# A change to a kernel

A Trainium2 kernel in Tile. Each change is traced through the code before it is run; then its result is given, and at the end why.

## The inputs

From the reference program:

~~~python
D_MODEL = 1024
BATCH = 1
SEQ = 2048
DEPTH = 1
N_META = 16
D_SSM = D_MODEL // 2
D_POOL = D_MODEL - D_SSM
SSM_GROUP = 16
SSM_GROUPS = D_SSM // SSM_GROUP
SSM_STATE = 64
POOL_WINDOWS = (2, 4, 8, 16)
POOL_GROUPS = len(POOL_WINDOWS)
POOL_GROUP_DIM = D_POOL // POOL_GROUPS
D_FF = ((8 * D_MODEL // 3 + 255) // 256) * 256
STEP_MIN = 1e-3
STEP_MAX = 1e-1
EPS = 1e-6
_first_inputs = first_inputs
_narrow_inputs = first_inputs
CHUNK = 64
D_MIX = D_MODEL
D_ATT = D_MIX // 2
N_ATT_HEADS = 8
ATT_HEAD_DIM = D_ATT // N_ATT_HEADS
LEFT_CHUNKS = 8
BAND = (LEFT_CHUNKS + 1) * CHUNK
REL_CLIP = 128
D_GLA_V = D_MIX - D_ATT
N_GLA_HEADS = 4
D_GLA_K = D_GLA_V // 2
GLA_HEAD_K = D_GLA_K // N_GLA_HEADS
GLA_HEAD_V = D_GLA_V // N_GLA_HEADS
GLA_LOW_RANK = 16
GLA_TAU = 16.0
D_PLE = 256
LN_EPS = 1e-5
RMS_EPS = 1e-6
DEEPNORM_ALPHA = (2.0 * DEPTH) ** 0.25
DEEPNORM_BETA = (8.0 * DEPTH) ** -0.25
D_IN_PROJ = 4 * D_ATT + 2 * D_GLA_K + 2 * D_GLA_V + GLA_LOW_RANK
def setup_inputs(seed=0):
    out = dict(first_inputs(seed))
    for name, value in second_inputs(seed + 1).items():
        if name != "x":
            out[name + "_2"] = value
    return out
def setup_inputs(seed=0):
    import zlib
    import numpy as np
    out = dict(_drawn_inputs(seed))
    spreads = {}
    factors = {}
    for name, (base, spread) in spreads.items():
        noise = np.random.default_rng([zlib.crc32(name.encode()), seed]).standard_normal(out[name].shape)
        drawn = base * np.exp(spread * noise) if base else spread * noise
        out[name] = __import__('jax').numpy.asarray(drawn.astype(out[name].dtype))
    for name, factor in factors.items():
        out[name] = (out[name] * factor).astype(out[name].dtype)
    return out
~~~

## The kernel

This version passes the check below. Parts that the changes do not touch are left out, as marked.

~~~python
from contextlib import ExitStack
import concourse.bass as bass
import concourse.tile as tile
from concourse import mybir
F32 = mybir.dt.float32
F32R = mybir.dt.float32r
I32 = mybir.dt.int32
AF = mybir.ActivationFunctionType
ALU = mybir.AluOpType
PSUM = bass.MemoryType.PSUM
D = 1024
KT = 8
S = 2048
# ... lines 14 to 17 left out
NB = 384
T = 8
NCH = L // T
NCR = S // T
# ... lines 22 to 24 left out
NFF = 22
# ... lines 26 to 30 left out
class Build:
# ... lines 32 to 35 left out
    def tt(self, o, x, y, op, eng=None):
        return (eng or self.dve).tensor_tensor(out=o, in0=x, in1=y, op=op)
    def ts(self, o, x, s1, op0, s2=None, op1=None, eng=None):
        kw = {} if op1 is None else {"op1": op1}
        (eng or self.dve).tensor_scalar(out=o, in0=x, scalar1=s1, scalar2=s2, op0=op0, **kw)
    def stt(self, o, x, s, y, op0, op1):
        return self.dve.scalar_tensor_tensor(out=o, in0=x, scalar=s, in1=y, op0=op0, op1=op1)
    def fn(self, o, x, func, **kw):
        return self.act.activation(out=o, in_=x, func=func, **kw)
    def load(self, o, i):
        self.nc.sync.dma_start(out=o, in_=i)
    def store(self, o, i):
        self.nc.scalar.dma_start(out=o, in_=i)
    def rstd(self, p, ps, n, scale, eps, name, bufs=1, keep=None):
        v = (keep or p).tile([128, n], F32, tag=name, name=name, bufs=bufs)
        self.ts(v, ps, scale, ALU.mult, eps, ALU.add)
        return self.rsqrt(p, v, n)
    def rsqrt(self, p, v, n):
# ... lines 54 to 57 left out
        self.stt(t, t, -0.5, v, ALU.mult, ALU.mult)
        self.stt(v, t, 1.5, y, ALU.add, ALU.mult)
        return v
    def load_raw(self, wp, src, shape, keep=None, eng=None):
        if keep is not None and keep is self.fin:
            raw = keep.tile(shape, F32, tag=f"wr{shape[1]}", name="wr", bufs=1)
        else:
            raw = wp.tile(shape, F32, tag="wr", name="wr", bufs=2)
        self.load(raw, src)
        return raw, wp, shape, keep, eng
    def split_w(self, raw, wp, shape, keep=None, eng=None):
        if shape[1] == 2 and not keep:
            t = self.w2.tile([128, 2, 2, 128], F32R, tag="w2", name="w2")
            hi, lo = t[:, 0], t[:, 1]
            self.fn(hi, raw, AF.Copy)
            self.tt(lo, raw, hi.bitcast(F32), ALU.subtract, eng=eng or self.pool)
            return hi, lo
        bufs, n = wp.bufs, ""
        if keep:
            bufs, n = 5, str(shape[1])
        with ExitStack() as ctx:
            if keep is not None and keep is self.fin:
                for i in self.last:
                    ctx.enter_context(self.tc.issue_after(i.ins))
            return self.split_in(raw, keep or wp, shape, bufs, n, eng)
    def split_in(self, raw, p, shape, bufs, n, eng):
        hi = p.tile(shape, F32R, tag="wh" + n, name="wh", bufs=bufs)
        self.fn(hi, raw, AF.Copy)
        lo = p.tile(shape, F32R, tag="wl" + n, name="wl", bufs=bufs)
        self.tt(lo, raw, hi.bitcast(F32), ALU.subtract, eng=eng or self.pool)
        return hi, lo
    def load_w(self, *d, **k):
        return self.split_w(*self.load_raw(*d, **k))
    def weights(self, stage):
        a, sh = self.a, [128, KT, 128]
        if stage == "out":
            for _ in range(3):
                for m in range(8):
# ... lines 96 to 106 stand in the diff
                        yield a[src][m], sh, None, None
                else:
                    for i in range(4):
                        yield a[src][i // 2, i % 2], [128, 4, n], None, None
        def gate(m, keep=None):
            yield a["w_ple_gate_2"][m], sh, keep, self.dve if m % 2 else None
            yield a["w_ple_2"][m], [128, 2, 128], keep, self.dve
        for b in range(4):
            for m in range(8):
                yield a["w_out_2"][m], sh, None, self.dve if m % 2 else None
                if b == 3 and m >= 3:
                    yield from gate(m, self.fin)
            for m in range(8 if b < 3 else 3):
                yield from gate(m)
    def get_w(self, ahead=1):
        def more():
            d = next(self.w_all, None)
            if d is not None:
                self.w_raw.append(self.load_raw(self.wp, *d))
            return bool(self.w_raw)
        while len(self.w_next) < 1 + ahead and (self.w_raw or more()):
            self.w_next.append(self.split_w(*self.w_raw.pop(0)))
        if not self.w_raw:
            more()
        return self.w_next.pop(0)
    def mm3(self, ps, hi, lo, xh, xl, first=True, last=True):
        n = len(hi)
        for k in range(n):
            self.pe.matmul(ps, lhsT=hi[k], rhs=xh[k], start=(first and k == 0), stop=False)
            self.pe.matmul(ps, lhsT=hi[k], rhs=xl[k], start=False, stop=False)
            self.pe.matmul(ps, lhsT=lo[k], rhs=xh[k], start=False, stop=(last and k == n - 1))
    def tree(self, p, sq, n, eng, tag):
        t4 = p.tile([128, 4, n], F32, tag=tag + "4", name="t4")
        eng.tensor_tensor(out=t4, in0=sq[:, 0:4], in1=sq[:, 4:8], op=ALU.add)
        eng.tensor_tensor(out=t4[:, 0:2], in0=t4[:, 0:2], in1=t4[:, 2:4], op=ALU.add)
        t1 = p.tile([128, n], F32, tag=tag + "1", name="t1")
        eng.tensor_tensor(out=t1, in0=t4[:, 0], in1=t4[:, 1], op=ALU.add)
        return t1
    def run(self):
        tc, a = self.tc, self.a
        with ExitStack() as ctx:
# ... lines 148 to 154 stand in the diff
                                    ("gg_d", [512, S], F32), ("gv_d", [S, 528], F32), ("mix_d", [D, S], F32)):
                setattr(self, name, dram.tile(shape, dt, name=name))
            const = self.const = ctx.enter_context(tc.tile_pool(name="const", bufs=1))
            self.vec = {}
            self.phase_mix()
            self.phase_main()
    def setup(self):
        const, a = self.const, self.a
        for names, n in ((("norm2_g", "final_norm_g", "ln_in_g_2", "ln_in_b_2", "ln_g_2", "ln_b_2", "b_ple_gate_2"), KT),
                         (("ssm_norm_g", "pool_norm_g", "gla_norm_g_2"), 4)):
# ... lines 165 to 167 left out
    def phase_mix(self):
        tc, a = self.tc, self.a
        g1 = self.vec["norm1_g"] = self.const.tile([128, KT], F32, name="v_norm1_g")
# ... lines 171 to 180 left out
        with ExitStack() as ctx:
            sp = self.sp = ctx.enter_context(tc.tile_pool(name="ssm", bufs=1))
            psx = self.psx = ctx.enter_context(tc.tile_pool(name="psx", bufs=2, space=PSUM))
            xp = ctx.enter_context(tc.tile_pool(name="xa", bufs=1, side="right"))
            wp = self.wpa = ctx.enter_context(tc.tile_pool(name="wpa", bufs=4, side="right"))
# ... lines 186 to 189 left out
            with tc.tile_pool(name="sst", bufs=1) as self.st_:
                ws = []
                for b in range(NBLK):
                    if b == 0:
                        ws = [self.load_w(wp, a["w_in"][0], [128, KT, 128])]
                    xh, xl = self.mix_load(b, xp)
                    self.mix_square(b, xp)
                    if b == 0:
                        ws += [self.load_w(wp, a["w_in"][m], [128, KT, 128], eng=self.dve) for m in range(1, 4)]
# ... lines 199 to 217 left out
            todo, n, prev = [], 0, None
            for b in range(NBLK):
                xh, xl = self.mix_load(b, xp)
# ... lines 221 to 275 left out
        self.same = self.sr.tile([128, T, 16], F32, name="same", bufs=1)
# ... lines 277 to 282 left out
        ps = self.psx.tile([128, NCR], F32, tag="y", name="yst")
        self.pe.matmul(ps, lhsT=self.same.rearrange("p a b -> p (a b)"), rhs=self.yacc, start=True, stop=True)
# ... lines 285 to 298 left out
    def mix_load(self, b, xp):
# ... lines 300 to 303 left out
        for q in range(4):
            raw = xp.tile([128, 2, NB], F32, tag="xraw", name="xraw", bufs=3)[:, :, 0:n]
            self.load(raw, xv[:, 2 * q:2 * q + 2, t0:t0 + n])
            hi = xp.tile([128, 2, NB], F32R, tag="xh", name="xh", bufs=6)
            lo = xp.tile([128, 2, NB], F32R, tag="xl", name="xl", bufs=6)
            for i in range(2):
                k = 2 * q + i
                h, l_ = hi[:, i, 0:n], lo[:, i, 0:n]
# ... lines 312 to 325 left out
        tiles = self.tiles_of(b)
# ... lines 327 to 331 left out
        ps = psa.tile([128, NB], F32, tag="acc", name="r1_ps")
# ... lines 333 to 338 left out
    def mix_u(self, b, m, w, xh, xl, xp, psa):
        hi, lo = w
        t0, n = BLOCKS[b]
        ps = psa.tile([128, NB], F32, tag="acc", name="acc")[:, 0:n]
# ... lines 343 to 351 left out
    def mix_v(self, i, c, ws, xh, xl, xp, psa):
        n = c.stop - c.start
        ps = psa.tile([128, 512], F32, tag="acc", name="acc")
        for k in range(KT):
            j = 4 * (k % 2)
            hi, lo = (w[:, j:j + 4].rearrange("p a b -> p (a b)") for w in ws[k // 2])
# ... lines 358 to 363 left out
    def mix_pool(self, i, vt, prev, xp, psa):
        ps = psa.tile([128, 4, 128], F32, tag="acc", name="band_ps")
# ... lines 366 to 380 left out
        sq = self.wpa.tile([128, KT, 128], F32, tag="wr", name="vsq", bufs=2)[:, 0:4]
# ... lines 382 to 392 left out
    def ssm_params(self):
        sp, a = self.sp, self.a
        tt, ts, stt = self.tt, self.ts, self.stt
        def pt(name, shape=None):
            return sp.tile(shape or [128, G], F32, name=name)
        def tmp(name, shape=None, bufs=1):
            return self.st_.tile(shape or [128, G], F32, tag="tmp_" + name, name="tmp_" + name, bufs=bufs)
# ... lines 400 to 510 left out
        for _ in range(3):
# ... lines 512 to 566 left out
    def sl(self, name, shape, bufs=2):
# ... lines 568 to 570 left out
        tt, pool, dve = self.tt, self.pool, self.dve
# ... lines 572 to 588 left out
        ps = psx.tile([128, GB, 128], F32, tag="y", name="m1t_ps")
# ... lines 590 to 593 left out
        ps = psx.tile([16, GB, 128], F32, tag="y", name="k_ps")
# ... lines 595 to 625 left out
    def ssm_run(self, bt):
        psx, tt, pool = self.psx, self.tt, self.pool
        def tl(name, shape, bufs=2):
# ... lines 629 to 635 left out
        for g in range(GB):
# ... lines 637 to 663 left out
            sq = self.yacc if gi == 0 else tl("th", [128, NCR])
# ... lines 665 to 670 left out
    def split(self, o_hi, o_lo, x, eng=None):
        self.fn(o_hi, x, AF.Copy)
        self.tt(o_lo, x, o_hi.bitcast(F32), ALU.subtract, eng=eng or self.pool)
    def add_sq(self, s, x, first, eng=None):
        if first:
            self.fn(s, x, AF.Square)
            return
        t = self.tmp("sq", 2)
        self.fn(t, x, AF.Square)
        self.tt(s, s, t, ALU.add, eng=eng or self.pool)
    def total(self, s, psp=None, tag="st", bufs=1):
        if psp is None and self.ffn:
            tag, bufs = "ps", 8
        ps = (psp or self.ps).tile([128, 512], F32, tag=tag, name="st", bufs=bufs)
        hi = self.tp.tile([128, 512], F32R, tag="sq", name="sq", bufs=2)
        self.tot_n += 1
        lo = self.tp.tile([128, 512], F32R, tag="rr" if self.fp is not None and self.tot_n % 2 else "rs_t", name="sl")
        self.fn(hi, s, AF.Copy)
        self.tt(lo, s, hi.bitcast(F32), ALU.subtract)
        self.pe.matmul(ps, lhsT=self.ones_r, rhs=hi, start=True, stop=False)
        self.pe.matmul(ps, lhsT=self.ones_r, rhs=lo, start=False, stop=True)
        return ps
    def phase_main(self):
        tc = self.tc
        self.tot_n, self.credit, self.rate, self.fill, self.todo, self.ev_n = 0, 0.0, 0.0, [], [], 0
        self.bg, self.ffn, self.slot_n, self.r2_todo = [], False, 0, []
        self.fp = self.fin = None
        with ExitStack() as ctx:
            x0 = ctx.enter_context(tc.tile_pool(name="xring0", bufs=16, side="right"))
            self.tp = ctx.enter_context(tc.tile_pool(name="tmp", bufs=1, side="right"))
            self.wp = ctx.enter_context(tc.tile_pool(name="wring", bufs=2, side="right"))
# ... lines 702 to 704 left out
            self.ts(self.g2s, self.vec["ssm_norm_g"], 0.5, ALU.mult)
            self.hb = self.tp.tile([128, KT], F32, name="hb")
            self.ts(self.hb, self.vec["b_ple_gate_2"], 0.5, ALU.mult)
            self.r2, self.acc = {}, {}
            self.w_all, self.w_raw, self.w_next = self.weights("out"), [], []
            with tc.tile_pool(name="ffn", bufs=1) as self.fp:
                self.xr.append(self.fp)
                with tc.tile_pool(name="psf", bufs=8, space=PSUM) as self.ps:
                    self.ffn = True
                    self.w_next.append(self.get_w(0))
                    self.xm = {b: [None] * KT for b in range(4)}
                    for part in (1, 0):
                        ins = [self.mix_in(b, part) for b in (0, 1)]
                        self.bg = ins
                        self.run_bg()
                        if part:
                            start = self.mix_start()
                    self.bg = [self.mix_in(b, part) for b in (2, 3) for part in (1, 0)]
                    self.mix_out((0, 1), start)
                    self.run_bg()
                    self.bg = [self.gu_in(0)]
                    self.mix_out((2,), steps=(4, 6))
# ... lines 727 to 733 stand in the diff
                            self.bg = [self.gu_in(1)]
                        else:
# ... lines 736 to 742 stand in the diff
                    self.ffn = False
                self.xr.pop()
            self.fp = None
            self.w2 = ctx.enter_context(tc.tile_pool(name="w2", bufs=1))
            self.ps_p = ctx.enter_context(tc.tile_pool(name="psp", bufs=2, space=PSUM))
            self.ps_v = ctx.enter_context(tc.tile_pool(name="psv", bufs=2, space=PSUM))
            with tc.tile_pool(name="att", bufs=1) as self.ap_, tc.tile_pool(name="gla", bufs=1) as self.gp, \
                    tc.tile_pool(name="pss", bufs=1, space=PSUM) as self.ps_s, \
                    tc.tile_pool(name="pst", bufs=2, space=PSUM) as self.ps_t:
# ... lines 752 to 757 left out
                self.stage, self.rate = 0, 2.0
                self.proj_half(0, 1, xs)
                xs = self.proj_in(1)
                self.stage, self.rate = 1, 3.0
                self.proj_half(1, 0, xs)
                self.stage = 2
                self.proj_half(1, 1, xs)
                self.stage, self.rate = 3, 2.4
# ... lines 766 to 770 left out
            with tc.tile_pool(name="fin", bufs=1) as self.fin, tc.tile_pool(name="psn", bufs=2, space=PSUM) as self.ps_n:
                self.out_block(3, xin)
    def x1(self, name, at=None):
        if self.ffn and at is None:
# ... lines 775 to 778 left out
        p = self.xr[self.x_n % 36 >= 16 if at is None else at]
        self.x_n += 1
        return p.tile([128, 512], F32R, tag="x", name=name)
    def xtile(self, at=None):
        return self.x1("xh", at), self.x1("xl", at)
    def tmp(self, tag, bufs=1, name=None):
        return self.tp.tile([128, 512], F32, tag=tag, name=name or tag, bufs=bufs)
    def bg_step(self, n=1):
        while n and self.bg:
            if next(self.bg[0], None) is None:
                self.bg.pop(0)
            else:
                n -= 1
    def run_bg(self):
        while self.bg:
            self.bg_step()
    def halves(self, x, f, eng=None):
        self.fn(x[0], f, AF.Copy)
        self.tt(x[1], f, x[0].bitcast(F32), ALU.subtract, eng=eng)
    def mix_in(self, b, part):
# ... lines 799 to 801 left out
        r = self.tmp("s", 2)
# ... lines 803 to 806 left out
        for k in range(4):
            x = self.xtile()
            raw, f = self.tmp("raw", 4), self.tmp("t", 2)
            if part:
                self.load(raw, self.yp_d[k * 128:(k + 1) * 128, t0:t0 + 512])
                self.stt(f, raw, self.vec["pool_norm_g"][:, k:k + 1], r, ALU.mult, ALU.mult)
            else:
                self.load(by_t(raw), self.ys_d[k, :, :, t0 // T:t0 // T + 64].rearrange("t p c -> p t c"))
                self.stt(by_c(f), raw.rearrange("p (t c) -> p c t", t=T), self.g2s[:, k:k + 1],
                         r.rearrange("p (t c) -> p c t", t=T), ALU.mult, ALU.mult)
            self.halves(x, f, self.pool if k % 2 else None)
# ... lines 818 to 820 left out
    def mix_mm(self, ps, w, b, part):
        ks = range(4 * part, 4 * part + 4)
        x = self.xm[b]
        self.mm3(ps, [w[0][:, k] for k in ks], [w[1][:, k] for k in ks], [x[k][0] for k in ks], [x[k][1] for k in ks],
                 first=part == 1, last=part == 0)
    def mix_ps(self):
        return self.ps.tile([128, 512], F32, tag="ps", name="mo", bufs=8)
    def mix_start(self):
        out = []
        for m in range(2):
            w = self.get_w(0 if m else 1)
            pss = [self.mix_ps() for _ in range(2)]
            for i in range(2):
                self.mix_mm(pss[i], w, i, 1)
            out.append((w, pss))
        return out
# ... lines 837 to 843 stand in the diff
                for part in (1, 0)[m < len(start):]:
                    self.mix_mm(pss[i], w, b, part)
                c = slice(b * 512, b * 512 + 512)
                xr, h = self.tmp("raw", 4), self.tmp("t", 2)
                self.load(xr, a["x"][m * 128:(m + 1) * 128, NMETA + c.start:NMETA + c.stop])
                self.tt(h, pss[i], xr, ALU.add)
                self.store(self.h1_d[m * 128:(m + 1) * 128, c], h)
                self.add_sq(ss[i], h, m == 0)
            if m == 2:
                for x in before:
                    self.mix_r2(*x)
            if (m or not start) and m in steps:
                self.bg_step()
        self.r2_todo = list(zip(bs, ss))
        if last:
            self.gu_prime()
            for _ in self.gw_steps:
                pass
    def mix_r2(self, b, ss):
        r = self.rstd(self.tp, self.total(ss), 512, 1.0 / D, EPS, "rr")
        self.store(self.r2_d[b:b + 1], r[0:1])
    def gu_in(self, half):
        r = []
        for i in range(2):
            t = self.fp.tile([128, 512], F32, tag="st2", name="r2", bufs=2)
            self.load(t, self.r2_d[2 * half + i:2 * half + i + 1].to_broadcast([128, 512]))
            r.append(t)
        self.xg = {p: [] for p in (1, 2, 6, 5, 7, 3, 4)}
        g = self.vec["norm2_g"]
        def fetch(k):
# ... lines 874 to 880 stand in the diff
        four = fetch(0)
        yield 1
        for k in range(4):
            for f, kk, i in four:
                self.stt(f, f, g[:, kk:kk + 1], r[i], ALU.mult, ALU.mult)
            b11, b12, b21, b22 = (f[0] for f in four)
            t1 = self.fp.tile([128, 512], F32, tag="ls", name="t1", bufs=3)
            self.tt(t1, b12, b11, ALU.subtract)
            self.tt(b12, b22, b12, ALU.subtract)
# ... lines 890 to 892 left out
            self.halves(x[1], b11)
            self.halves(x[2], b21)
            self.tt(b11, b22, t1, ALU.subtract)
            self.halves(x[6], b11, self.pool)
            self.halves(x[5], t1)
            self.halves(x[7], b12)
            self.halves(x[3], b22, self.pool)
            self.tt(b21, b21, b11, ALU.subtract)
            self.halves(x[4], b21)
            for p in x:
                self.xg[p].append(x[p])
            if k < 3:
                four = fetch(k + 1)
            yield 1
    def gu_load(self, j, up):
        if up:
            t = self.fp.tile([128, KT, 128], F32, tag="wru", name="wru", bufs=2)
        else:
            t = self.wp.tile([128, KT, 128], F32, tag="wr", name="wr", bufs=2)
        self.load(t, self.a["w_up" if up else "w_gate"][j])
# ... lines 913 to 918 stand in the diff
            w[p] = (h[:, lo4], l_[:, lo4])
            if q:
                w[q] = (h[:, hi4], l_[:, hi4])
        put(1, 2, *self.split_in(rg, self.wp, [128, KT, 128], 2, "", None))
# ... lines 923 to 930 stand in the diff
        self.tt(s2, ru[:, hi4], ru[:, lo4], ALU.subtract)
        th = self.fp.tile([128, 4, 128], F32R, tag="wth", name="wth", bufs=1)
        tl = self.fp.tile([128, 4, 128], F32R, tag="wtl", name="wtl", bufs=1)
        self.halves((th, tl), s2)
        put(6, None, th, tl)
        self.tt(rg[:, lo4], rg[:, lo4], s2, ALU.add)
        self.tt(rg[:, hi4], rg[:, hi4], s2, ALU.subtract)
        yield 1
        sh = self.fp.tile([128, KT, 128], F32R, tag="wsh", name="wsh", bufs=1)
        sl = self.fp.tile([128, KT, 128], F32R, tag="wsl", name="wsl", bufs=1)
        self.halves((sh, sl), rg)
        put(5, 3, sh, sl)
        yield 1
# ... lines 944 to 949 stand in the diff
    def gu_half(self, half):
        def product(ps, p, first, last):
            hi, lo = w[p]
            x = self.xg[p]
            ks = range(4)
            for k in ks:
                for n, (l_, r_) in enumerate(((hi, 0), (hi, 1), (lo, 0))):
                    self.pe.matmul(ps, lhsT=l_[:, k], rhs=x[k][r_], start=(first and k == n == 0),
                                   stop=(k == 3 and n == 2), skip_group_check=True)
        def bank(name):
            return self.ps.tile([128, 512], F32, tag="ps", name=name, bufs=8)
        def gated(g):
            th = self.tmp("raw", 4)
# ... lines 963 to 974 stand in the diff
            s1 = self.tmp("t", 2)
            self.fn(s1, pa, AF.Copy)
            product(pb, 2, True, True)
            self.tt(s1, pb, s1, ALU.add)
            h0 = gated(s1)
# ... lines 980 to 990 stand in the diff
            pc = bank("pc")
            product(pc, 5, True, False)
            p5 = self.tmp("raw", 4)
            self.fn(p5, pc, AF.Copy)
            next(nw, None)
            product(pa, 7, False, False)
            self.tt(p5, pa, p5, ALU.add)
            product(pc, 3, False, True)
# ... lines 999 to 1089 stand in the diff
    def proj_in_steps(self):
        self.ffn, self.x_n, self.xs1 = False, 20, []
        self.ffn = True
        for i in range(2):
            xs = []
            for k in range(KT):
                n = 20 + i * 16 + 2 * k
                xs += self.load_x(self.h2_d, slice(i * 512, i * 512 + 512), k + 1, k, int(n % 36 >= 16))
                yield 1
            self.xs1.append(xs)
    def norm(self, b):
        vec = self.vec
        gf = vec["final_norm_g"]
        c = slice(b * 512, b * 512 + 512)
        sq, sz, kept = self.stats[b % 2]
        def tiles(k):
            out = []
            for i in range(k, min(k + 2, KT)):
                if kept:
                    out.append((i, kept[i]))
                    continue
                t = self.fp.tile([128, 512], F32, tag="nh", name="nh", bufs=2)
# ... lines 1112 to 1118 stand in the diff
        r = self.rstd(self.tp, self.total(sq), 512, 1.0 / D, EPS, "ls", 3, self.fp)
        ts = tiles(0)
        yield 1
        sv = self.tmp("s", 2)
        for k in range(0, KT, 2):
            for i, z in ts:
                self.stt(z, z, gf[:, i:i + 1], mt, ALU.mult, ALU.subtract)
                self.add_sq(sv, z, i == 0)
                if not kept:
                    self.store(self.h3_d[i * 128:(i + 1) * 128, c], z)
            ts = tiles(k + 2)
            yield 1
        ts = tiles(0)
        yield 1
        pv = self.total(sv)
        sr = self.tmp("s", 2)
        self.tt(sr, r, r, ALU.mult)
        self.tt(sr, sr, pv, ALU.mult)
        s = self.rstd(self.tp, sr, 512, 1.0 / D, LN_EPS, "ls", 3, self.fp)
        self.tt(s, s, r, ALU.mult)
        yield 1
        for k in range(0, KT, 2):
            for i, z in ts:
                self.stt(z, z, vec["ln_in_g_2"][:, i:i + 1], s, ALU.mult, ALU.mult)
                self.fn(z, z, AF.Identity, bias=vec["ln_in_b_2"][:, i:i + 1])
                self.store(self.h2_d[i * 128:(i + 1) * 128, c], z)
            ts = tiles(k + 2)
            yield 1
    def step(self):
        for g in self.todo.pop(0) if self.todo else ():
            next(g, None)
    def pump(self, n=1.0):
        self.credit = min(self.credit + n * self.rate, 3.0)
        while self.credit >= 1 and self.fill and self.fill[0][0] <= self.stage:
            self.credit -= 1
            self.advance()
    def advance(self):
        if next(self.fill[0][1], None) is None:
            self.fill.pop(0)
    def drain(self, block):
        while self.fill and not {("a", block), ("g", block)} <= self.made:
            self.advance()
    def both(self, x, nx, y, ny):
        c = 0
        while nx or ny:
            c += ny
            if nx and next(x, None) is None:
# ... lines 1166 to 1168 left out
            while c >= nx and ny:
                c -= nx
                if next(y, None) is None:
# ... lines 1172 to 1174 left out
                if not nx:
                    c = 0
    def mmp(self, ps, w, x):
        hi, lo = w
        for k in range(0, KT, 4):
            ks = range(k, k + 4)
            self.mm3(ps, [hi[:, j] for j in ks], [lo[:, j] for j in ks], [x[j][0] for j in ks], [x[j][1] for j in ks],
                     first=k == 0, last=k == 4)
            self.pump(0.5)
# ... lines 1184 to 1190 stand in the diff
            self.tt(x[1], raw, x[0].bitcast(F32), ALU.subtract)
            xs.append(x)
        return xs
    def proj_in(self, half):
        return [self.load_x(self.h2_d, slice(half * 1024 + i * 512, half * 1024 + i * 512 + 512)) for i in range(2)]
    def bank(self, n, name):
        if self.ffn:
            return self.ps.tile([128, 512], F32, tag="ps", name=name, bufs=8)[:, 0:n]
        return self.ps_p.tile([128, n], F32, tag="p", name=name)
    def evac(self):
        self.ev_n += 1
        if self.fp is not None:
            return self.slot([128, 512], F32, "ev")
        return self.tmp("s", 2) if self.ev_n % 4 < 2 else self.tmp("t", 2)
    def proj_half(self, half, part, xs):
        a = self.a
        t0 = half * 1024
        def tokens(src, n, done):
            for cb in range(2):
                ws = [self.get_w(), self.get_w(0)]
                for t in range(8):
                    pt = self.bank(n, "pv")
                    x = xs[t // 4]
                    c = slice((t % 4) * 128, (t % 4) * 128 + 128)
                    for k in range(KT):
                        whi, wlo = ws[k // 4]
                        xh, xl = x[k][0][:, c], x[k][1][:, c]
                        self.pe.matmul(pt, lhsT=xh, rhs=whi[:, k % 4], start=(k == 0), stop=False)
                        self.pe.matmul(pt, lhsT=xh, rhs=wlo[:, k % 4], start=False, stop=False)
                        self.pe.matmul(pt, lhsT=xl, rhs=whi[:, k % 4], start=False, stop=(k == KT - 1))
                    self.pump(0.5)
                    done(cb, t0 + t * 128, pt)
                    if half == part == 0:
                        self.bg_step()
        def put_v(cb, t, pt):
            o = self.evac().bitcast(F32R).rearrange("p (j e x d) -> p j e x d", j=2, e=2, x=2)
            pv = pt.rearrange("p (j e d) -> p j e d", j=2, e=2)
            for e in range(2):
                self.fn(o[:, :, e, e], pv[:, :, e], AF.Copy)
            for e in range(2):
                self.tt(o[:, :, e, 1 - e], pv[:, :, e], o[:, :, e, e].bitcast(F32), ALU.subtract)
            self.store(self.vh_d[t:t + 128, cb * 512:(cb + 1) * 512], o.rearrange("p j e x d -> p (j e x d)").bitcast(F32))
# ... lines 1233 to 1241 left out
        for dst, tiles, scale in ((("q", 4, -0.125), ("k", 4, 1.0)),
# ... lines 1243 to 1245 left out
            for m in range(tiles):
                w = self.get_w()
                for i in range(2):
# ... lines 1249 to 1251 left out
                    if dst in "qk":
                        hi, lo = (self.evac().bitcast(F32R) for _ in range(2))
# ... lines 1254 to 1266 left out
    def bias_table(self):
        for h in range(8):
            e, f = (self.fp.tile([128, 512], F32, tag="nh", name="e", bufs=2) for _ in range(2))
            self.load(e[:, 0:257], self.a["rel_rev"][:, h])
            self.ts(e[:, 0:257], e[:, 0:257], -1.0, ALU.mult)
            self.dve.tensor_copy(out=f, in_=e[:, 0:1].to_broadcast([128, 512]))
            c = self.eb_d[:, h * 768:(h + 1) * 768]
            self.store(c[:, 0:512], f)
            self.store(c[:, 512:768], e[:, 1:257])
            yield 1
# ... lines 1277 to 1351 left out
    def att_turn(self, cur, ch):
# ... lines 1353 to 1361 left out
        hi, lo = self.PT[0][ch], self.PT[1][ch]
        self.fn(hi[:, o], tp[:, o], AF.Copy)
        self.tt(lo[:, o], tp[:, o], hi[:, o].bitcast(F32), ALU.subtract)
    def att_out(self, cur):
# ... lines 1366 to 1376 left out
        hi, lo = slice(e * 64, e * 64 + 64), slice(64 - e * 64, 128 - e * 64)
        tmp = self.tmp("sq", 2)[:, 0:256]
# ... lines 1379 to 1417 left out
    def gla_part(self, nbs):
        units = [(2 * nb + b, hp) for nb in nbs for b in range(2) for hp in range(2)]
        nxt = self.gla_gates(*units[0])
        yield 1
        for n, (b, hp) in enumerate(units):
            u = self.gla_inputs(*nxt)
            yield 1
            for pr in range(2):
                x = self.gla_inner(u, pr)
                yield 1
                if pr == 0 and n + 1 < len(units):
                    nxt = self.gla_gates(*units[n + 1])
# ... lines 1430 to 1439 left out
        tl, tt = self.gl_tile, self.tt
# ... lines 1441 to 1458 left out
        self.fn(az, z, AF.Abs, bias=b)
        self.ts(mn, z, b, ALU.add, 0.0, ALU.min)
        self.fn(az, az, AF.Exp, scale=-1.0)
        self.fn(az, az, AF.Ln, bias=self.ones[:, 0:1])
# ... lines 1463 to 1466 left out
        self.fn(eL, Lc, AF.Exp, scale=1.0 / 16)
        self.fn(en, Lc, AF.Exp, scale=-1.0 / 16)
# ... lines 1469 to 1471 left out
        self.fn(ed, ed, AF.Exp, scale=1.0 / 16)
# ... lines 1473 to 1476 left out
        tl, tt = self.gl_tile, self.tt
# ... lines 1478 to 1485 left out
        tt(kp, k, eL, ALU.mult, eng=self.pool)
        tt(ed, k, ed, ALU.mult, eng=self.pool)
# ... lines 1488 to 1496 left out
        at, kt = self.attm[pr % 2], self.ktp[pr % 2]
# ... lines 1498 to 1506 left out
    def gla_outer(self, u, pr, hp, x):
        kn, kp, kd, dec, gv, O = u
        at, kt = x
# ... lines 1510 to 1516 left out
        for h in range(2):
            self.pe.matmul(op[:, h], lhsT=gv[:, pr, h * 128:(h + 1) * 128], rhs=at[:, h], start=(h == 0), stop=False,
                           skip_group_check=True)
# ... lines 1520 to 1531 left out
    def gla_norm(self, u, nb, hp):
        O = u[5]
        c0 = slice(nb * 256, (nb + 1) * 256)
        sq = self.tmp("sq", 2)
        self.fn(sq, O.rearrange("p a b -> p (a b)"), AF.Square)
        ps = self.total(sq, self.ps_v, "v", 2)
# ... lines 1538 to 1542 left out
        self.fn(gt, gg, AF.Tanh, scale=0.5)
# ... lines 1544 to 1555 left out
    def out_block(self, b, xin, nxt=None):
# ... lines 1557 to 1560 left out
        rr, xin, kept = [], None, []
# ... lines 1562 to 1583 left out
        for m in range(KT):
# ... lines 1585 to 1589 left out
            if m == 5 and nxt is not None:
                self.drain(nxt)
                xin = self.out_in(nxt, 0)
        n = self.out_norm(b, res)
        self.todo = [[n], [n], [n]]
# ... lines 1595 to 1611 left out
        self.last = ia, self.stt(r, th, 0.5, r, ALU.mult, ALU.add)
    def last_gates(self, c, rr, pp, ws):
        N = 256
        norms = []
        tiles = [self.x1("res", 0).bitcast(F32) for _ in range(KT)]
        for m in range(3):
            self.out_gate(m, self.get_w(), self.get_w(), rr, pp, tiles[m], slice(0, 512))
        for part in range(2):
            cs = slice(part * N, part * N + N)
            res = [t[:, cs] for t in tiles]
            sz = self.fin.tile([128, N], F32, tag="sz", name="sz", bufs=1)
# ... lines 1623 to 1636 left out
        for _ in range(2):
            next(norms[1], None)
    def last_norm(self, cols, h, pm, N, last):
# ... lines 1640 to 1643 left out
        for k in range(KT):
            self.tt(h[k], h[k], mz, ALU.subtract, eng=self.pool if k % 3 == 2 else self.dve)
            sq = p.tile([128, N], F32, tag="sq", name="sq", bufs=3)
# ... lines 1647 to 1663 left out
    def out_norm(self, b, h):
        vec = self.vec
        sz = self.tmp("s", 2)
# ... lines 1667 to 1669 left out
        ps = self.total(sz, self.ps_v, "v", 2)
# ... lines 1671 to 1676 left out
        ps = self.total(sv, self.ps_v, "v", 2)
# ... lines 1678 to 1683 left out
def layouts(i):
# ... lines 1685 to 1692 left out
    def w(m):
        K,N=m.shape
# ... lines 1695 to 1740 left out
~~~

## The check

Each version is built for the chip and then run in the instruction-level simulator with its race detector on. The run must end, and the outputs must be finite and agree with the reference within bounds. A version can fail by a data race, a semaphore race, a deadlock, NaN or inf, wrong values, a read of memory that it has not written, or a refusal by the build. The simulator fills memory that was never written with NaN and refuses most reads of bytes that still belong to an earlier tile. Tile gives a tile its slot at its first write; tiles of one tag take their slots in the order in which the code first writes them, while other ready work may be reordered; a deadlock over slots is found when the kernel is built.

## Change 1, to the kernel above

~~~diff
--- before.py
+++ after.py
@@ -96,11 +96,6 @@
                     yield a["w_out"][m], sh, None, None if m % 2 else self.dve
             return
         for _ in range(2):
-            for j in range(NFF):
-                yield a["w_down"][j], sh, None, None
-        if stage == "down0":
-            return
-        for _ in range(2):
             for src, n in (("w_av", 256), ("w_in_2", 16), ("w_gv", 264), ("w_in_2", 20)):
                 if src == "w_in_2":
                     for m in range(n - 16 and 16, n):
@@ -148,7 +143,7 @@
             dram = ctx.enter_context(tc.tile_pool(name="dram", bufs=1, space=bass.MemoryType.DRAM))
             for name, shape, dt in (("u_d", [4, T, 128, NCH], F32), ("yp_d", [512, S], F32), ("ys_d", [4, T, 128, NCR], F32),
                                     ("h1_d", [D, S], F32), ("h2_d", [D, S], F32), ("r2_d", [4, 512], F32), ("ryp_d", [1, S], F32), ("rys_d", [T, NCR], F32),
-                                    ("h3_d", [D, S], F32), ("hid_d", [4, NFF, 128, 2, 512], F32),
+                                    ("h3_d", [D, S], F32), ("hd_d", [2, 7, NFF // 2, 128, 512], F32), ("sd_d", [4, NFF // 2, 128, 512], F32),
                                     ("eb_d", [128, 8 * 768], F32), ("qh_d", [512, S], F32), ("ql_d", [512, S], F32),
                                     ("kh_d", [512, S], F32), ("kl_d", [512, S], F32), ("vh_d", [S, 1024], F32),
                                     ("ag_d", [512, S], F32), ("gq_d", [256, S], F32), ("gk_d", [256, S], F32),
@@ -727,7 +722,7 @@
                     self.mix_out((3,), steps=(1, 4), last=True)
                     self.run_bg()
                     for half in range(2):
-                        self.bg = [self.norm(0), self.norm(1)] if half else [self.bias_table()]
+                        self.bg = [self.norm(1), self.norm(0)] if half else [self.bias_table()]
                         self.gu_half(half)
                         self.run_bg()
                         if half == 0:
@@ -736,7 +731,7 @@
                             self.bg = [self.proj_in_steps()]
                         self.down(half)
                         self.run_bg()
-                    self.bg = [self.norm(2), self.norm(3)]
+                    self.bg = [self.norm(3), self.norm(2)]
                     xs = self.xs1
                     self.proj_half(0, 0, xs)
                     self.run_bg()
@@ -837,7 +832,8 @@
     def mix_out(self, bs, start=(), steps=range(8), last=False):
         a = self.a
         before, self.r2_todo = self.r2_todo, []
-        ss = [self.fp.tile([128, 512], F32, tag="hid" if bs[0] else "st2", name="ss", bufs=2) for _ in bs]
+        ss = [self.fp.tile([128, 512], F32, tag="st2" if len(bs) > 1 else "hc" if bs[0] == 2 else "hd",
+                           name="ss", bufs=len(bs)) for _ in bs]
         for m in range(8):
             w, pss = start[m] if m < len(start) else (self.get_w(), [self.mix_ps() for _ in bs])
             for i, b in enumerate(bs):
@@ -874,7 +870,7 @@
             out = []
             for n, (kk, i) in enumerate(((k, 0), (k, 1), (k + 4, 0), (k + 4, 1))):
                 t0 = half * 1024 + i * 512
-                f = self.tmp("s", 2) if n % 2 else self.fp.tile([128, 512], F32, tag="nh", name="nh", bufs=2)
+                f = self.tmp("t" if half else "s", 2) if n % 2 else self.fp.tile([128, 512], F32, tag="nh", name="nh", bufs=2)
                 self.load(f, self.h1_d[kk * 128:(kk + 1) * 128, t0:t0 + 512])
                 out.append((f, kk, i))
             return out
@@ -913,6 +909,8 @@
         return t
     def gu_w(self, j):
         rg, ru = self.gu_raws
+        nxt = self.gu_js[j + 1:j + 2]
+        j = self.gu_js[j]
         w = self.gw = {}
         lo4, hi4 = slice(0, 4), slice(4, 8)
         def put(p, q, h, l_):
@@ -923,8 +921,8 @@
         yield 1
         if ru is None:
             ru = self.gu_load(j, True)
-        if j + 1 < NFF:
-            self.gu_raws = [self.gu_load(j + 1, up) for up in (False, True)]
+        if nxt:
+            self.gu_raws = [self.gu_load(nxt[0], up) for up in (False, True)]
         self.tt(ru[:, lo4], rg[:, lo4], ru[:, lo4], ALU.subtract, eng=self.pool)
         yield 1
         s2 = self.tmp("sq", 2).rearrange("p (a b) -> p a b", a=4)
@@ -944,6 +942,7 @@
         put(7, 4, *self.split_in(ru, self.wp, [128, KT, 128], 2, "", None))
         yield 1
     def gu_prime(self):
+        self.gu_js = [i // 2 + i % 2 * (NFF // 2) for i in range(NFF)]
         self.gu_raws = [self.gu_load(0, False), None]
         self.gw_steps = self.gu_w(0)
         next(self.gw_steps)
@@ -963,12 +962,17 @@
             self.fn(th, g, AF.Tanh, scale=0.5)
             self.stt(th, th, 1.0, g, ALU.add, ALU.mult)
             return th
-        def put(i, h):
-            x = self.fp.tile([128, 2, 512], F32R, tag="hid", name="hid", bufs=2)
-            self.split(x[:, 0], x[:, 1], h)
-            self.store(self.hid_d[2 * half + i, j], x.bitcast(F32))
+        def keep(name):
+            return self.fp.tile([128, 512], F32, tag=name, name=name, bufs=1)
+        def less(o, x, y):
+            self.tt(o, x, y, ALU.subtract, eng=self.pool)
+        def put(p, x):
+            self.store(self.hd_d[half, p - 1, jj], x)
+        sums = iter(()) if half else self.down_sums()
         for j in range(NFF):
+            jj, late = j // 2, j % 2
             w = self.gw
+            next(sums, None)
             nw = self.gu_w(j + 1) if j + 1 < NFF else iter(())
             pa, pb = bank("pa"), bank("pb")
             product(pa, 1, True, False)
@@ -980,11 +984,10 @@
             next(nw, None)
             next(nw, None)
             if j == NFF - 1:
-                self.w_all = self.weights(f"down{half}")
-                self.w_next.append(self.get_w(0))
                 self.down_start(half)
-                self.fetch()
-                self.fetch()
+                self.dn_load()
+                self.dn_load()
+                self.dn_split()
             product(pa, 6, False, False)
             s2 = self.tmp("t", 2)
             self.fn(s2, pa, AF.Copy)
@@ -999,91 +1002,171 @@
             self.tt(s2, pc, s2, ALU.add)
             h1 = gated(s2)
             next(nw, None)
-            if j == NFF - 1:
-                self.fetch()
-                self.fetch()
-            self.tt(h1, h1, p5, ALU.mult)
-            put(1, h1)
+            if late:
+                self.tt(h1, h1, p5, ALU.mult)
+                put(3, h1)
+                less(hb, h1, hb)
+                put(7, hb)
+                less(hc, h1, hc)
+                put(6, hc)
+            else:
+                hb = keep("hb")
+                self.tt(hb, h1, p5, ALU.mult)
+            next(sums, None)
             if j == 0 and self.r2_todo:
                 self.mix_r2(*self.r2_todo.pop())
             if j % 2:
                 self.bg_step()
             product(pa, 4, False, True)
-            self.tt(h0, pa, h0, ALU.mult)
-            put(0, h0)
+            if late:
+                self.tt(h0, pa, h0, ALU.mult)
+                put(2, h0)
+                less(ha, h0, hc)
+                put(4, ha)
+            else:
+                ha, hc = keep("ha"), keep("hc")
+                self.tt(ha, pa, h0, ALU.mult)
+                put(1, ha)
+                less(hc, hb, ha)
+                put(5, hc)
             next(nw, None)
             self.bg_step()
     def slot(self, shape, dt, name):
-        tag, bufs = (("wru", 2), ("wru", 2), ("wsh", 1), ("wsl", 1), ("hid", 2), ("hid", 2))[self.slot_n % 6]
+        tag, bufs = (("wru", 2), ("wru", 2), ("wsh", 1), ("wsl", 1), ("hc", 1), ("hd", 1))[self.slot_n % 6]
         self.slot_n += 1
         return self.fp.tile(shape, dt, tag=tag, name=name, bufs=bufs)
+    SUMS = {5: 0, 7: 1, 3: 2, 6: 3}
+    def down_sums(self):
+        wd, h = self.a["w_down"], NFF // 2
+        def fetch(j, m):
+            t = self.fp.tile([128, 4, 128], F32, tag="ls", name="sd", bufs=3)
+            self.load(t[:, 0:2], wd[j][:, m::4])
+            self.load(t[:, 2:4], wd[j + h][:, m::4])
+            return t
+        todo = [(j, m) for j in range(h) for m in range(4)]
+        nxt = fetch(*todo[0])
+        yield 1
+        for i, (j, m) in enumerate(todo):
+            t = nxt
+            if i + 1 < len(todo):
+                nxt = fetch(*todo[i + 1])
+            for o, x, y, op in ((1, 0, 1, ALU.subtract), (3, 3, 1, ALU.subtract), (0, 0, 3, ALU.add), (2, 2, 3, ALU.subtract)):
+                self.tt(t[:, o], t[:, x], t[:, y], op, eng=self.pool)
+            self.store(self.sd_d[:, j, :, m * 128:(m + 1) * 128].rearrange("s p c -> p s c"), t)
+            if i % 22 != 21 or i > 30:
+                yield 1
     def down_start(self, half):
-        self.order = []
-        for b in (2 * half, 2 * half + 1):
-            self.order += [(b, j, None) for j in range(NFF)]
-            if b == 1:
-                self.order.append(None)
-            self.order += [(b, None, q) for q in range(4)]
-        self.got = []
-    def fetch(self):
-        if self.order and self.order[0] is None:
-            self.order.pop(0)
-            self.slot_n += 2
-        if self.order:
-            b, j, q = self.order.pop(0)
-            if q is None:
-                x = self.slot([128, 2, 512], F32R, "hin")
-                self.load(x.bitcast(F32), self.hid_d[b, j])
-            else:
-                x = self.slot([128, 2, 512], F32, "h1")
-                self.load(x, self.pair(self.h1_d, b, q))
-            self.got.append(x)
-    def pair(self, d, b, q):
-        return d[q * 256:(q + 1) * 256, b * 512:(b + 1) * 512].rearrange("(k p) t -> p k t", p=128)
+        self.dn_half, self.dn_l, self.dn_s, self.dn_raw, self.dn_ops = half, 0, 0, [], []
+        self.dn = [(p, j) for p in (1, 2, 6, 5, 7, 3, 4) for j in range(NFF // 2)]
+    def dn_load(self):
+        n = self.dn_l
+        if n == len(self.dn):
+            return
+        self.dn_l += 1
+        p, j = self.dn[n]
+        if n % 2 == 0:
+            self.dn_w = self.wp.tile([128, 2, 512], F32, tag="wr", name="wr", bufs=2)
+        w = self.dn_w[:, n % 2]
+        if p in self.SUMS:
+            self.load(w, self.sd_d[self.SUMS[p], j])
+        else:
+            c = 4 * (p == 4)
+            self.load(w, self.a["w_down"][j + (p != 1) * (NFF // 2)][:, c:c + 4].rearrange("p a b -> p (a b)"))
+        x = self.tmp("s", 2) if n < 2 else self.tmp("raw", 4)
+        self.load(x, self.hd_d[self.dn_half, p - 1, j])
+        self.dn_raw.append((w, x))
+    def dn_split(self):
+        if not self.dn_raw or self.dn_s == len(self.dn):
+            return
+        w, x = self.dn_raw.pop(0)
+        if self.dn_s % 3 == 1:
+            wh, wl, xh, xl = (self.fp.tile([128, 512], F32R, tag=t, name=t, bufs=1) for t in ("wth", "wtl", "hc", "hd"))
+        else:
+            h, l_ = (self.wp.tile([128, 2, 512], F32R, tag=t, name=t, bufs=2) for t in ("wh", "wl"))
+            wh, xh, wl, xl = h[:, 0], h[:, 1], l_[:, 0], l_[:, 1]
+        self.halves((wh, wl), w)
+        self.halves((xh, xl), x)
+        self.dn_s += 1
+        self.dn_ops.append((wh, wl, xh, xl))
     def down(self, half):
         gf = self.vec["final_norm_g"]
-        self.fetch()
-        self.stats = []
-        for i in range(2):
+        for _ in range(3):
+            self.dn_load()
+        self.dn_split()
+        pb, pa = ([self.ps.tile([128, 512], F32, tag="ps", name=n, bufs=8) for _ in range(4)] for n in ("pb", "pa"))
+        outs = [(i, m) for i, m0 in ((0, 0), (1, 4), (1, 0), (0, 4)) for m in range(m0, m0 + 4)]
+        h1, kept, sums, hold, post = [], [[None] * KT for _ in range(2)], {}, {}, []
+        def fetch():
+            if outs:
+                i, m = outs.pop(0)
+                if half:
+                    t = kept[i][m] = self.fp.tile([128, 512], F32, tag="x", name="h3", bufs=20)
+                else:
+                    t = self.fp.tile([128, 512], F32, tag=("ha", "hb")[m % 2], name="h3", bufs=1)
+                b = 2 * half + i
+                self.load(t, self.h1_d[m * 128:(m + 1) * 128, b * 512:(b + 1) * 512])
+                h1.append((t, i, m))
+        def out(x):
+            o, i, m = h1.pop(0)
             b = 2 * half + i
-            pss = []
-            for j in range(NFF):
-                x = self.got.pop(0)
-                hi, lo = self.get_w()
-                for m in range(KT):
-                    if j == 0:
-                        pss.append(self.ps.tile([128, 512], F32, tag="ps", name="dn", bufs=8))
-                    self.mm3(pss[m], [hi[:, m]], [lo[:, m]], [x[:, 0]], [x[:, 1]], first=j == 0, last=j == NFF - 1)
-                self.fetch()
-                if (j % 4 == 1 and not i) if half == 0 else i:
-                    self.bg_step()
-            if i and half == 0:
-                self.gu_prime()
-                next(self.gw_steps)
-                next(self.gw_steps)
-            kept = []
-            if i:
-                sq, sz = (self.fp.tile([128, 512], F32, tag="st2", name="st2", bufs=2) for _ in range(2))
+            self.stt(o, x, 0.5, o, ALU.mult, ALU.add)
+            first = i not in sums
+            if first:
+                sums[i] = [self.tmp("s", 2) if i == 0 else self.fp.tile([128, 512], F32, tag="st2", name="st2", bufs=2)
+                           for _ in range(2)]
+            sq, sz = sums[i]
+            self.add_sq(sq, o, first)
+            if first:
+                self.ts(sz, o, gf[:, m:m + 1], ALU.mult)
             else:
-                sq, sz = self.tmp("s", 2), self.tmp("s", 2)
-            for q in range(4):
-                x = self.got.pop(0)
-                for e in range(2):
-                    m = 2 * q + e
-                    o = x[:, e]
-                    if half:
-                        o = self.fp.tile([128, 512], F32, tag="x", name="h3", bufs=20)
-                        kept.append(o)
-                    self.stt(o, pss[m], 0.5, x[:, e], ALU.mult, ALU.add)
-                    self.add_sq(sq, o, m == 0)
-                    if m:
-                        self.stt(sz, o, gf[:, m:m + 1], sz, ALU.mult, ALU.add)
-                    else:
-                        self.ts(sz, o, gf[:, 0:1], ALU.mult)
-                if not half:
-                    self.store(self.pair(self.h3_d, b, q), x)
-                self.fetch()
-            self.stats.append((sq, sz, kept))
+                self.stt(sz, o, gf[:, m:m + 1], sz, ALU.mult, ALU.add)
+            if not half:
+                self.store(self.h3_d[m * 128:(m + 1) * 128, b * 512:(b + 1) * 512], o)
+            fetch()
+        def places(p):
+            two = [self.fp.tile([128, 2, 512], F32, tag=t, name="hold", bufs=n)
+                   for t, n in ((("wsh", 1), ("wsl", 1)) if p == 5 else (("wru", 2), ("wru", 2)))]
+            hold[p] = [t[:, e] for t in two for e in range(2)]
+        def done(p, m):
+            ps = (pa if p in (1, 6, 7, 4) else pb)[m]
+            if p in (1, 6, 5):
+                if m == 0:
+                    places(p)
+                self.fn(hold[p][m], ps, AF.Copy)
+            elif p == 4:
+                out(ps)
+            else:
+                x = hold[{2: 1, 7: 5, 3: 6}[p]][m]
+                self.tt(x, ps, x, ALU.add)
+                out(x)
+        for _ in range(2):
+            fetch()
+        for n, (p, j) in enumerate(self.dn):
+            self.dn_split()
+            self.dn_load()
+            wh, wl, xh, xl = self.dn_ops.pop(0)
+            ps = pa if p in (1, 6, 7, 4) else pb
+            for m in range(4):
+                c = slice(m * 128, m * 128 + 128)
+                for i, (l_, r_) in enumerate(((wh, xh), (wh, xl), (wl, xh))):
+                    self.pe.matmul(ps[m], lhsT=l_[:, c], rhs=r_, start=(p in (1, 2, 5) and j == i == 0),
+                                   stop=(j == NFF // 2 - 1 and i == 2), skip_group_check=True)
+            if post:
+                done(*post.pop(0))
+            if j == NFF // 2 - 1:
+                post += [(p, m) for m in range(4)]
+            if n % 4 == 1:
+                self.bg_step()
+            if n == 75:
+                if half:
+                    self.w_all = self.weights("proj")
+                    self.w_next.append(self.get_w(0))
+                else:
+                    self.gu_prime()
+                    next(self.gw_steps)
+        while post:
+            done(*post.pop(0))
+        self.stats = [(*sums[i], kept[i] if half else []) for i in range(2)]
         if half == 0:
             for _ in self.gw_steps:
                 pass
@@ -1112,7 +1195,7 @@
                 self.load(t, self.h3_d[i * 128:(i + 1) * 128, c])
                 out.append((i, t))
             return out
-        for _ in range(3 if b % 2 == 0 else 0):
+        if b % 2:
             yield 1
         mt = self.fp.tile([128, 512], F32, tag="ls", name="mt", bufs=3)
         self.ts(mt, self.total(sz), 1.0 / D, ALU.mult)
@@ -1184,7 +1267,7 @@
     def load_x(self, src, cols, n=KT, k0=0, at=None):
         xs = []
         for k in range(k0, n):
-            raw = self.tmp("raw", 4)
+            raw = self.fp.tile([128, 512], F32, tag="nh", name="nh", bufs=2) if self.ffn else self.tmp("raw", 4)
             self.load(raw, src[k * 128:(k + 1) * 128, cols])
             x = self.xtile(at)
             self.fn(x[0], raw, AF.Copy)
~~~

### Trace

1. The diff, hunk by hunk.
   - `weights`: the "down" stage is removed.
   - DRAM: `hid_d` is replaced by `hd_d` [2,7,11,128,512] and `sd_d` [4,11,128,512].
   - `phase_main`: the norm order becomes `norm(1), norm(0)`, then `norm(3), norm(2)`.
   - `mix_out`: `ss` moves to st2, hc or hd.
   - `gu_in`: half 1 uses tag t instead of s.
   - `gu_w` and `gu_prime`: a new j order, `gu_js`.
   - `gu_half`: keeps ha, hb and hc, stores seven operands, and interleaves `down_sums`.
   - `slot`: hid becomes hc and hd.
   - `down_sums`, `dn_load`, `dn_split` and `down`: a seven-product scheme on 8 ps banks, with stats in tmp s (i == 0) and st2 (i == 1).
   - `norm`: the opening yields change.
   - `load_x`: raw moves to nh while `ffn` is set.

2. Order of j. `gu_js` is 0, 11, 1, 12, ..., 10, 21. With `jj, late = j // 2, j % 2`, trip 0 is K tile 0, trip 1 is tile 11, and trip 21 is tile 21 with jj 10. At the last trip `nxt` is empty, so nothing is prefetched. The indices agree.

3. Right operands. Name the early h0 B11, the early h1 B12, the late h0 B21 and the late h1 B22. The code stores:
   - p1 = B11
   - p5 = B12-B11 = T1
   - p3 = B22
   - p7 = B22-B12
   - p6 = B22-T1 = T2
   - p2 = B21
   - p4 = B21-T2

   The slots ha, hb and hc each live from one even trip to the following odd trip. The next even `keep` reuses them after those stores, so one buffer suffices.

4. Left operands. `t` holds A11, A21, A12, A22. The four operations give:
   - t1 = A11-A21
   - t3 = A22-t1 = A21+A22-A11
   - t0 = A11+t3 = A21+A22
   - t2 = A12-t3

   `SUMS = {5: 0, 7: 1, 3: 2, 6: 3}` assigns exactly these. The plain cases take tile j columns 0:4 for p1, j+11 columns 0:4 for p2, and j+11 columns 4:8 for p4.

5. Is all of `sd_d` written before `down(0)` reads it? There are 44 items with 22 trips of two `next(sums, None)` calls. The first call only primes. The rule `if i % 22 != 21 or i > 30` skips the yield at i = 21, so 43 further calls cover 44 items. All stores are emitted by the end of trip 21. The first read of `sd_d` is for p6, entry 22 of `self.dn`.

6. Do the sums come out right? The order is 1, 2, 6, 5, 7, 3, 4, with start only for 1, 2 and 5.
   - pa holds P1 and is copied to hold[1] during p2. pb = P2, and P1+P2 is C11, matching `outs` (0, 0..3).
   - pa then becomes P1+P6, copied to hold[6] during p5. pb restarts as P5, after `done(2)` read it during p6.
   - pa += P7, and with hold[5] this is C22, matching (1, 4..7).
   - pb += P3, and with hold[6] this is C12, matching (1, 0..3).
   - pa += P4 with T4 negated is C21, matching (0, 4..7).

   Each `done` is emitted before the same bank's next product, and each start clears only its own bank, so the Trainium skill's rule about `first_mm` clearing a bank does no harm here.

7. The split ring: `dn_split` takes wh/wl (2 slots each) for dn_s%3 of 0 or 2, and wth/wtl/hc/hd for 1. One split is emitted in `gu_half`, one before the loop, and one per n. Split 3 at n = 1 reuses the slots of split 0, whose matmul is emitted at n = 0. Split 4 at n = 2 reuses those of split 1, whose matmul was at n = 1. The last split is at n = 74, before `n == 75`. No cycle arises here.

8. Space. Tag hid was 2 × 4 KiB = 8 KiB. The tags ha, hb, hc and hd are 4 × 2 KiB = 8 KiB. `wr` [128,2,512] equals [128,8,128], and wth [128,512] equals [128,4,128]. There is no growth.

9. `gu_in(1)` in `down(0)` steps at n = 1, 5, 9, 13, 17 and 21, so its st2 and t tiles are finished early. The first i = 1 output comes from `done(7)` at n = 55, when st2 is taken for `sums[1]`. That order is sound. The first i = 0 output comes from `done(2)` at n = 22 and takes both slots of tag s: `self.tmp("s", 2) if i == 0`. The two earlier s tiles, from `dn_load` with n < 2, were released by splits 0 and 1.

10. When are those two s tiles released? `self.stats` is `[(sq, sz) of i 0, (sq, sz) of i 1]`. The only readers after `down(0)` are `self.total(sz)` and `self.total(sq)` in `norm` with b % 2 == 0, that is `norm(0)`. `self.bg` is now `[self.norm(1), self.norm(0)]`, and `bg_step` only advances `self.bg[0]`. So `norm(1)` is emitted in full first.

11. `norm(1)` takes `sq, sz, kept = self.stats[1]`, the st2 pair. It makes `mt` and `r`, then `sv = self.tmp("s", 2)`, first written by `self.add_sq(sv, z, i == 0)`. Tag s has two slots, and both hold `sums[0]`. `sv` therefore waits for reads that `norm(0)` emits later. In the version before, block 0's s pair was read by `norm(0)` before its own `sv`, so the slots came free.

12. Could reordering bring `norm(0)`'s reads forward? Its `total(sz)` copies into `hi`, tag sq with two slots, and tiles of one tag are first written in code order. Ahead of it in tag sq are the seven squares of `norm(1)`: `t = self.tmp("sq", 2)`, each released by `self.tt(s, s, t, ALU.add)`, which needs `sv`. At most two are written, and the third waits on the first. The `total(sv)` split also uses sq. So `norm(0)`'s `hi` can never precede them, the s tiles are not released, and `sv` never gets a slot. The cycle is sv → `norm(0)` total → tag sq → `norm(1)` adds → sv. The question stays open in no direction: it closes as a cycle.

13. Remaining places. `norm(3), norm(2)` in half 1 has the same shape, with `sums[0]` in s and stats[1] read first. `load_x` on nh has two slots, released by its two splits. `mix_out` with hc, hd and st2 has its `ss` read by `mix_r2`; the block 3 pair is popped at j == 0, after which hd is first used by `dn_split`. The block 2 `ss` in hc is read at m == 2 of `mix_out((3,))`, before `keep("hc")`. Those close.

14. Weighing. The arithmetic, PSUM reuse and space hold. The certain fault is the pair of s slots held for `norm(0)` while `norm(1)` asks for one first. It does not depend on timing, and slot deadlocks are found while the kernel is built, before any value is computed. The forecast is a deadlock on tag s.

Verdict before the run: it deadlocks (chance of passing: 5 in 100).

### Result

The version deadlocked.

~~~text
DeadlockException: Deadlock detected!
Tile h3_14899 (needed by I-14900, InstDMACopy from kernel.py::46) is waiting for a slot of tag 'x' of pool 'ffn' (bufs=20); all of that tag's slots are held by xh_10091, xh_10093, xh_10095, xh_10097, xh_10099, xh_10101, xh_10103, xh_10224, xh_10226, xh_10228, xl_10092, xl_10094, xl_10096, xl_10098, xl_10100, xl_10102, xl_10104, xl_10225, xl_10227, xl_10229.
Tile s_11920 (needed by I-11922, InstActivation from kernel.py::44) is waiting for a slot of tag 's' (without tag= or offset=, a tile's tag is its name) of pool 'tmp' (bufs=2); all of that tag's slots are held by s_10277, s_10278.
Tile nh_12078 (needed by I-12079, InstDMACopy from kernel.py::46) is waiting for a slot of tag 'nh' (without tag= or offset=, a tile's tag is its name) of pool 'ffn' (bufs=2); all of that tag's slots are held by nh_11896, nh_11931.
Tile wr_12279 (needed by I-12280, InstDMACopy from kernel.py::46) is waiting for a slot of tag 'wr' (without tag= or offset=, a tile's tag is its name) of pool 'wring' (bufs=2); all of that tag's slots are held by wr_11969, wr_12118.
Tile sq_12074 (needed by I-12075, InstActivation from kernel.py::44) is waiting for a slot of tag 'sq' (without tag= or offset=, a tile's tag is its name) of pool 'tmp' (bufs=2); all of that tag's slots are held by sq_11925, sq_12069.
Tile wru_12281 (needed by I-12282, InstDMACopy from kernel.py::46) is waiting for a slot of tag 'wru' (without tag= or offset=, a tile's tag is its name) of pool 'ffn' (bufs=2); all of that tag's slots are held by wru_11971, wru_12120.
Tile wh_12374 (needed by I-12375, InstActivation from kernel.py::44) is waiting for a slot of tag 'wh' (without tag= or offset=, a tile's tag is its name) of pool 'wring' (bufs=2); all of that tag's slots are held by wh_12229, wh_12275.
If the tiles on a line above must be live at the same time, raise bufs= for their tag or give some of them another tag.
[cut]
~~~

## Trying a fix

Steps 10 to 12 found it: s_11920 is the sv of norm(1), and s_10277 and s_10278 are sums[0], kept for norm(0). The repair is to give the s pair to block 1, whose norm comes first, and st2 to block 0.

~~~diff
--- before.py
+++ after.py
@@ -1113,5 +1113,5 @@
             first = i not in sums
             if first:
-                sums[i] = [self.tmp("s", 2) if i == 0 else self.fp.tile([128, 512], F32, tag="st2", name="st2", bufs=2)
+                sums[i] = [self.tmp("s", 2) if i else self.fp.tile([128, 512], F32, tag="st2", name="st2", bufs=2)
                            for _ in range(2)]
             sq, sz = sums[i]
~~~

norm(1) and norm(3) now read their s pair before writing sv, and norm(0) and norm(2) keep theirs in st2. Block 0 takes st2 at n = 22, after the last gu_in(1) step at n = 21. Both halves are covered and no space is added. The other waits look downstream; left-out lines or a second hidden wait are the remaining risk. Chance of passing: 80 in 100.

The patched version passed the check.

The pass confirms the cure: the s pair now belongs to the block whose norm comes first, in both halves, and the changed norm order stays. The patched version was not run on a chip. No order is added, and no part of the change or planned overlap is given up. The same line mends the `[self.norm(3), self.norm(2)]` place, which no run tested alone.

## Why change 1 failed

The rule that decides the case comes from the code and from the settled order of slots: tiles of one tag are first written in code order, so a reader whose own copy stands behind a request in tag `sq` cannot be moved ahead of that request to free tag `s`. Before the change `norm(0)` ran first and freed the pair before any other norm asked for `sv`.

On a chip. The build stops while the instructions are being ordered, so no program exists and nothing reaches a chip.

The trace in hindsight. Steps 10, 11 and 12 decided the case and hold: the readers in the wrong order, the request for `s`, and the cycle through tag `sq`. Recounts agree with steps 5, 7 and 9: 43 calls cover 44 items, the last split falls at n = 74, and the first block 1 output comes at n = 55.

The second instance named in step 13, `[self.norm(3), self.norm(2)]`, is not reported by name in the printed part of the message, which is cut; the patched line swaps the tags for both halves, so the patched version lacks it. The failing run could not test the arithmetic of steps 3 to 6, since the build stopped. The patched version leaves that arithmetic as it was, and its outputs agreed with the reference.

To carry over. When a change reorders generators that free shared slots, check for each tag whose slots are all held that the last reader of the tile to be replaced comes before the request that needs its slot, or can run before it. A reader that comes later in the code is safe if nothing that it needs waits for that request, so follow its copies through any other tag written in code order.
